# A change to a kernel

A Trainium2 kernel in Tile. Each change is traced through the code before it is run; then its result is given, and at the end why.

## The inputs

From the reference program:

~~~python
D_MODEL = 1024
BATCH = 1
SEQ = 512
DEPTH = 2
GRID_W = 64
CTX_LEN = 256
HEAD_DIM = 64
A_HEADS = 8
A_KV_HEADS = 2
A_WINDOW = 128
A_BLOCK = 128
B_HEADS = 8
NA_ROWS = 8
NA_COLS = 16
QA_W = A_HEADS * HEAD_DIM
KVA_W = A_KV_HEADS * HEAD_DIM
QKVB_W = B_HEADS * HEAD_DIM
EVEN_SPLITS = (QA_W, QA_W + KVA_W, QA_W + 2 * KVA_W, QA_W + 2 * KVA_W + QKVB_W, QA_W + 2 * KVA_W + 2 * QKVB_W)
EVEN_IN = QA_W + 2 * KVA_W + 3 * QKVB_W
EVEN_OUT = (A_HEADS + B_HEADS) * HEAD_DIM
C_HEADS = 16
C_Q_RANK = 384
C_KV_RANK = 256
C_NOPE = 64
C_ROPE = 32
C_V = 64
C_IN = C_Q_RANK + C_KV_RANK + C_ROPE
C_OUT = C_HEADS * C_V
Q_BLOCK = 128
D_FF = 4 * D_MODEL
N_EVEN = (DEPTH + 1) // 2
N_ODD = DEPTH // 2
ROPE_THETA = 10000.0
NORM_EPS = 1e-6
NEG_INF = -1e30
kernel_name = 'hybrid_prefix_dit_block'
~~~

The reference program's inputs, by name, type and shape:

~~~text
x: float32 [1, 512, 1024]
c: float32 [1, 1024]
ctx: float32 [1, 256, 1024]
c_ctx: float32 [1024]
ada_w: float32 [2, 1024, 6144]
ada_b: float32 [2, 6144]
norm_mix: float32 [2, 1024]
norm_mlp: float32 [2, 1024]
mlp_w1: float32 [2, 1024, 4096]
mlp_w2: float32 [2, 4096, 1024]
e_w_in: float32 [1, 1024, 2304]
e_w_out: float32 [1, 1024, 1024]
a_q_norm: float32 [1, 64]
a_k_norm: float32 [1, 64]
a_sink: float32 [1, 8]
b_q_norm: float32 [1, 64]
b_k_norm: float32 [1, 64]
b_rpb: float32 [1, 8, 15, 31]
o_w_in: float32 [1, 1024, 672]
o_qa_norm: float32 [1, 384]
o_kva_norm: float32 [1, 256]
o_w_uq: float32 [1, 384, 1536]
o_w_ukv: float32 [1, 256, 2048]
o_qn_nope: float32 [1, 64]
o_qn_rope: float32 [1, 32]
o_kn_nope: float32 [1, 64]
o_kn_rope: float32 [1, 32]
o_w_out: float32 [1, 1024, 1024]
~~~

## The kernel

This version passes the check below. Parts that the changes do not touch are left out, as marked.

~~~python
from collections import defaultdict
from contextlib import ExitStack
import numpy as np
import concourse.bass as bass
import concourse.tile as tile
from concourse import mybir
from concourse._compat import with_exitstack
F32 = mybir.dt.float32
F32R = mybir.dt.float32r
BF16 = mybir.dt.bfloat16
AF = mybir.ActivationFunctionType
ALU = mybir.AluOpType
AX = mybir.AxisListType
NL = 512
NCX = 256
NT = NL + NCX
EPS = 1e-6
RPB_PAD = 24
SEG = ((0, NL), (NL, NCX))
WCOLS = 1024
UNITS0_OF = {"kva": 0, "qa01": 1, "qa23": 2, "kqb0": 3, "kqb1": 4, "kqb2": 5, "kqb3": 6}
class Clock:
    LAG = {("pe", "act"): 0.2, ("pe", "dve"): 0.2, ("act", "pe"): 0.25, ("dve", "pe"): 0.25, ("pool", "pe"): 0.2,
           ("pool", "dve"): 0.08, ("dma", "pe"): 0.0, (None, "pe"): 0.0}
    def __init__(self):
        self.t = defaultdict(float)
        self._done = defaultdict(lambda: (0.0, None))
        self._used = defaultdict(lambda: (0.0, None))
# ... lines 29 to 39 left out
    def done(self, a, eng="pe"):
# ... lines 41 to 92 left out
class Engine:
    def __init__(self, eng, name, clock):
        self.eng, self.name, self.clock = eng, name, clock
# ... lines 96 to 102 left out
class Ring:
    def __init__(self, clock, pool, tags, shape, dtype=F32):
        self.clock, self.pool, self.shape, self.dtype = clock, pool, shape, dtype
        self.free = [(0.0, t) for t in tags]
        self.held = {}
    def ready(self):
        return min(self.free)[0] if self.free else None
    def need(self, n):
        return Need(self, n)
    def get(self, name, shape=None, dtype=None):
        slot = min(self.free)
        self.free.remove(slot)
        t = self.pool.tile(list(shape or self.shape), dtype or self.dtype, tag=slot[1], bufs=1, name=name)
        self.clock.set_done(t, slot[0], None)
        self.clock.set_used(t, slot[0], None)
        self.held[t.tensor.name] = slot[1]
        return t
    def put(self, t):
        n = t.tensor.name
        self.free.append((self.clock.used(t), self.held.pop(n)))
class Need:
    def __init__(self, ring, n):
        self.ring, self.n = ring, n
# ... lines 126 to 128 left out
class Slots:
    def __init__(self, tiles):
        self.free = list(tiles)
        self.gone = []
    def drop(self, t):
        self.gone.append(t)
        self.free = [f for f in self.free if f is not t]
    def ready(self):
        return 0.0 if self.free else None
    def get(self):
        return self.free.pop(0)
    def put(self, t):
        if not any(t is g for g in self.gone):
            self.free.append(t)
def weave(clock, streams):
    live = []
# ... lines 145 to 212 left out
):
    nc = tc.nc
    ctx.enter_context(tc.manual_schedule())
    ck = Clock()
# ... lines 217 to 223 left out
    wp = ctx.enter_context(tc.tile_pool(name="wp", bufs=1))
    sm = ctx.enter_context(tc.tile_pool(name="sm", bufs=4))
    pp = ctx.enter_context(tc.tile_pool(name="pp", bufs=1, space=bass.MemoryType.PSUM))
# ... lines 227 to 230 left out
    def banks(*ids):
        return Ring(ck, pp, [f"b{i}" for i in ids], [128, 512])
# ... lines 233 to 276 left out
    class Weights:
        def __init__(self, seq):
            self.seq, self.at = seq, 0
            self.raws = ring(wp, "raw", 3, [128, WCOLS])
            self.his = ring(wp, "wh", 3, [128, WCOLS], F32R)
            self.los = ring(wp, "wl", 3, [128, WCOLS], F32R)
            self.loaded, self.split = [], []
            self.spare = 0
# ... lines 285 to 292 left out
        def pump(self, force=False):
            while self.loaded and self.his.ready() is not None and (
                    force or ck.done(self.loaded[0][0]) <= ck.t["pe"]):
# ... lines 296 to 303 left out
        def take(self, name):
            if not self.split:
                self.load()
                self.pump(True)
            w = self.split.pop(0)
            assert w[2] == name, (w[2], name)
            self.pump()
            return w[0:2]
        def release(self, w):
            self.his.put(w[0])
            self.los.put(w[1])
            self.pump()
    def pick(n, psum):
        a = ck.t["act"] + 0.19 + n / 1200
        d = ck.t["dve"] + 0.07 + n / (960 if psum else 1920)
        return act if a < d else dve
    def copy(dst, src, psum=True):
        e = pick(src.free_size(), psum)
        if e is act:
# ... lines 323 to 325 left out
    def pick2(n):
        d = ck.t["dve"] + 0.07 + n / 960
        p = ck.t["pool"] + 0.3 + 2.3 * n / 1000
# ... lines 329 to 332 left out
    def hi_of(dst, src, g=None):
        e = pick(src.free_size(), True)
        if e is act:
            act.activation(dst, src, AF.Copy, scale=1.0 if g is None else g)
        elif g is None:
# ... lines 338 to 340 left out
    def lo_of(dst, src, hi, g=None):
        if g is None:
# ... lines 343 to 345 left out
    def tile8(wt):
        wh, wl = wt
        return lambda k: (wh[:, k * 128:(k + 1) * 128], wl[:, k * 128:(k + 1) * 128])
    def mm3(ps, w, a, first, last):
        wh, wl = w
        ah, al = a
        mm(ps, wh, ah, start=first, stop=False)
        mm(ps, wh, al, start=False, stop=False)
        mm(ps, wl, ah, start=False, stop=last)
    def cols(hl, t0, n):
        h, l = hl
        return lambda k: (h[:, k, t0:t0 + n], l[:, k, t0:t0 + n])
    def gemm(ps, w, a, kt=8):
        for k in range(kt):
            mm3(ps, w(k), a(k), k == 0, k == kt - 1)
    def mm3t(ps, a, w, first, last):
        wh, wl = w
        ah, al = a
        mm(ps, ah, wh, start=first, stop=False)
        mm(ps, ah, wl, start=False, stop=False)
        mm(ps, al, wh, start=False, stop=last)
    UNITS0 = ["kva", "qa01", "qa23"] + [x for i in range(4) for x in (f"kqb{i}", f"vb{i}")]
    seq = []
    for i, u in enumerate(UNITS0):
        if u[0] == "v":
            seq.append((e_w_v[int(u[2])], u))
        else:
            seq += [(e_w_in[UNITS0_OF[u], j], f"{u}_{j}") for j in range(2)]
    seq += [(e_w_out[m], f"eo{m}") for m in range(8)]
    def mlp_seq(layer):
        for c in range(4):
            for f in range(8):
                yield mlp_w1[layer, c * 8 + f], f"w1_{layer}_{c}_{f}"
# ... lines 379 to 388 stand in the diff
    sT = cp.tile([128, 8, 32], F32, name="sT")
    mod = [cp.tile([128, 48, 2], F32, name=f"mod{i}") for i in range(2)]
    def silu():
        dve.memset(sT, 0.0)
        e_c = sm.tile([128, 8, 2], F32, tag="ec", bufs=1, name="e_c")
        act.activation(e_c, cc_sb, AF.Exp, scale=-1.0)
        dve.tensor_scalar(e_c, e_c, 1.0, None, op0=ALU.add)
# ... lines 396 to 398 left out
    def ada_load(ring_, layer, j, e, k):
        raw = ring_.get(f"ada_raw{layer}{j}{e}{k}", [128, 4, 256])
        src = ada_w[layer, k * 128:(k + 1) * 128, j * 2048:(j + 1) * 2048]
# ... lines 402 to 407 left out
    def ada_finish(ps, mring, rows_, layer, j):
        row = rows_.get(f"ada_row{layer}{j}", [128, 512])
        copy(row, ps)
        yield [row, mring]
        pt = mring.get(f"ada_pt{layer}{j}", [128, 4, 128])
# ... lines 413 to 415 left out
        for cond in range(2):
            dve.tensor_tensor(
                mod[layer][:, 16 * j:16 * j + 16, cond].rearrange("p (g c) -> p g c", g=4),
                pt.rearrange("p c (g o) -> p o g c", g=4)[:, cond],
                adab_sb[:, layer, 16 * j:16 * j + 16].rearrange("p (g c) -> p g c", g=4),
                op=ALU.add,
            )
        mring.put(pt)
    def ada_stream(bank, mring, rows_, parts):
        steps = [(layer, j, e, k) for layer, j in parts for e in range(2) for k in range(8)]
        W.spare = 1
        yield [W.raws]
        nxt = ada_load(W.raws, *steps[0])
        ps = None
        for i, (layer, j, e, k) in enumerate(steps):
            raw = nxt
            yield [raw] + ([bank] if ps is None else [])
            if ps is None:
                ps = bank.get(f"ada_ps{layer}{j}")
            ada_mm(ps, e, k, raw)
            W.raws.put(raw)
            if i + 1 < len(steps):
                nxt = ada_load(W.raws, *steps[i + 1])
            if k == 7 and e == 1:
                yield [rows_]
                yield from ada_finish(ps, mring, rows_, layer, j)
                bank.put(ps)
                ps = None
        W.spare = 0
        W.load()
    def coefs(layer, which):
        a = cp.tile([128, 8, 2], F32, name=f"coef{layer}{which}")
        sc = mod[layer][:, 24 * which + 8:24 * which + 16, :]
        for cond in range(2):
            dve.scalar_tensor_tensor(
                a[:, :, cond], sc[:, :, cond], 1.0, norms_sb[:, which, layer, :],
                op0=ALU.add, op1=ALU.mult)
        return a, mod[layer][:, 24 * which:24 * which + 8, :]
    def gate(layer, which):
        return mod[layer][:, 24 * which + 16:24 * which + 24, :]
# ... lines 456 to 471 left out
    def run(g):
        for _ in g:
            pass
# ... lines 475 to 478 left out
    def spread(r, y, t0, n, p=(0, 128)):
        for t in range(n // 128):
            c = t0 // 128 + t
            mm(r[p[0]:p[1], t * 128:(t + 1) * 128], y[:, c:c + 1].to_broadcast([128, p[1] - p[0]]), ident,
               start=True, stop=True, skip_group_check=True)
    class Fold:
        def __init__(self, mring, xt, T, cf, tags, name):
            self.x, self.T, self.cf, self.name, self.mring = xt, T, cf, name, mring
            self.hh = area(tags[0]).tile([128, 8, T + 2], F32R, tag=tags[0], name=f"hh_{name}")
            self.hl = area(tags[1]).tile([128, 8, T + 2], F32R, tag=tags[1], name=f"hl_{name}")
            b = cf[1]
            copy(self.hh[:, :, NL:NL + 2], b, False)
            dve.tensor_tensor(self.hl[:, :, NL:NL + 2], b, self.hh[:, :, NL:NL + 2].bitcast(F32), op=ALU.subtract)
            self.parts = [(0, 0, NL, 0)] + ([(1, NL, NCX, NL + 2)] if T == NT else [])
        def put(self, k):
            a = self.cf[0]
            for si, t0, n, c0 in self.parts:
                act.activation(self.hh[:, k, c0:c0 + n], self.x[:, k, t0:t0 + n], AF.Copy, scale=a[:, k, si:si + 1])
                dve.scalar_tensor_tensor(self.hl[:, k, c0:c0 + n], self.x[:, k, t0:t0 + n], a[:, k, si:si + 1],
                                         self.hh[:, k, c0:c0 + n].bitcast(F32), op0=ALU.mult, op1=ALU.subtract)
            sq = sqs().get(f"nsq_{self.name}{k}")
            act.activation(sq[:, 0:self.T], self.x[:, k, 0:self.T], AF.Square)
            if k == 0:
                self.acc = sq
            elif k < 7:
                pool.tensor_tensor(self.acc[:, 0:self.T], self.acc[:, 0:self.T], sq[:, 0:self.T], op=ALU.add)
                sqs().put(sq)
            else:
                self.last = sq
        def stat(self):
            nb = self.T // 128
            st = self.mring.get(f"nst_{self.name}", [128, 16])
            for i, sq in enumerate((self.acc, self.last)):
                stats(st, sq, i, 2, nb)
                sqs().put(sq)
            box = []
            run(rsq([(st[:, 0:nb], 0, 1.0 / 1024)], nb, self.name, box))
            self.mring.put(st)
            self.r = qgs().get(f"fr_{self.name}")
            return box[0]
        def spread(self, y):
            for si, t0, n, _ in self.parts:
                r = self.mring.get(f"nr_{self.name}{si}")
                spread(r, y, t0, n)
                copy(self.r[:, t0:t0 + n], r[:, 0:n])
                self.mring.put(r)
        def free(self):
            qgs().put(self.r)
        def segs(self):
# ... lines 528 to 530 left out
        def evac(self, ps, seg, dst, box):
            _, _, parts, sh = seg
            if sh is not None:
                b = sm.tile([128, 2], F32, tag="bs", bufs=6, name=f"bs_{ps.tensor.name}")
                dve.tensor_copy(b, ps[:, sh:sh + 2])
                box.append(b)
            for si, t0, n, o in parts:
                dve.tensor_tensor(dst[:, t0:t0 + n], ps[:, o:o + n], self.r[:, t0:t0 + n], op=ALU.mult)
    class Half:
        def __init__(self, name, emit, locs, chunks, dst, ready, sdone=None, vdone=None, sink=None):
            self.name, self.emit, self.locs, self.chunks, self.dst, self.ready = name, emit, locs, chunks, dst, ready
            self.sdone, self.vdone, self.sink = sdone or (lambda: None), vdone or (lambda: None), sink
            self.vready = lambda: True
            self.scored = 0
            self.p = [None, None]
    class LazyV:
        def __init__(self, f):
            self.f = f
        def __getitem__(self, h):
            return self.f(h)
    def scores(halves, S, P, sums, h, turn):
        for i, hf in enumerate(halves):
# ... lines 553 to 586 left out
            S.put(c)
            for s, b, w, _ in loc:
                act.activation(p[:, b, 256:256 + w], s, AF.Exp, bias=nm[:, b:b + 1],
                               accum_out=hf.sums[:, 1, h, b:b + 1])
            for l in ls:
                S.put(l)
# ... lines 593 to 595 left out
            hf.two = bool(loc) or sink is not None
# ... lines 597 to 599 left out
    def values(halves, M, O, P, PT, RB, sums):
        for hf in halves:
# ... lines 602 to 605 left out
            def pv(ci):
                kn, v, b0, nb, _ = hf.chunks[ci]
# ... lines 608 to 611 left out
                PT.put(pts.pop(ci))
            for ci in range(nch):
                kn, v, b0, nb, cs = hf.chunks[ci]
                w = nb * 128
                yield [M, PT] + hf.p
# ... lines 617 to 621 left out
                pts[ci] = PT.get(f"pt_{hf.name}{ci}")
                copy(pts[ci][0:kn, 0:2 * w], pt[0:kn, 0:2 * w])
                M.put(pt)
                if ci == nch - 1:
                    for p in hf.p:
                        P.put(p)
                if ci:
                    yield [pts[ci - 1]] + ([O] if o is None else [])
                    if o is None:
                        o = O.get(f"o_{hf.name}")
# ... lines 632 to 646 left out
            yield [RB]
            rb = RB.get(f"rb_{hf.name}")
# ... lines 649 to 651 left out
            RB.put(rb)
            O.put(o)
            hf.vdone()
    def gemms(jobs, M):
        for job in jobs:
            yield [job.ready]
            yield from job.gemm(M)
            job.done = True
    def preps(jobs, M):
        for job in jobs:
            yield [lambda: job.done or job.early]
            yield from job.prep(M)
            job.prepped = True
    def finishes(jobs, M):
        for job in jobs:
            yield [lambda: job.prepped]
            yield from job.finish(M)
    class Job:
        def __init__(self, name, ready=None):
            self.name, self.ready = name, ready or (lambda: True)
            self.done, self.early, self.prepped = False, False, False
        def prep(self, M):
            yield from ()
    class Wide(Job):
# ... lines 676 to 681 stand in the diff
            w = tile8(wt)
            for i, seg in enumerate(self.segs):
                t0, n = seg[0], seg[1]
                a = cols(self.a, t0, n)
                yield [M, wt[0], wt[1], self.a[0], self.a[1]]
                ps = M.get(f"g_{self.name}{t0}")
                for k in range(8):
                    mm3(ps[:, 0:n], w(k), a(k), k == 0, k == 7)
                    if k < 7:
                        yield []
                if i == len(self.segs) - 1:
                    W.release(wt)
                self.evac(ps, seg)
                M.put(ps)
    GCUTS = [(0, 64), (64, 128), (192, 128), (320, 128), (448, 64), (512, 128), (640, 128)]
    def square(dst, src):
        n = src.free_size()
        if ck.t["act"] + 0.19 + n / 1200 < ck.t["pool"] + 0.3 + 2.3 * n / 1000:
# ... lines 700 to 712 left out
    def mixer0(hh, hl, ap, oT):
        S, O, M, A = banks(0, 1, 2), banks(3), banks(4, 5, 6), banks(7)
        P = ring(ap, "P", 3, [128, 2, 648])
        PT = ring(ap, "PT", 3, [128, 512])
        RB = ring(ap, "rb", 1, [128, 256])
        SU = ring(ap, "su", 3, [128, 2, 2, 2])
        QK = ring(ap, "s", 10, [128, NT], F32R)
        RAW = ring(ap, "ur", 5, [128, 2, 256])
        SQ = ring(ap, "usq", 2, [128, 512])
        VT = ring(ap, "vt", 1, [128, NT])
# ... lines 723 to 736 left out
        jobs, halves, named, finished = [], [], {}, []
        ha = lambda k, b: (hh[:, k, b * 128:(b + 1) * 128], hl[:, k, b * 128:(b + 1) * 128])
        class Unit(Job):
            def __init__(self, name, tiles):
                super().__init__(name)
                self.early = True
                self.tiles = tiles
                self.normed = [t for t in tiles if t[0] != "v"]
                self.cw = 128 * len(self.normed)
                self.r, self.out = [], {}
            def weights(self, wt):
                return lambda k: tuple(x[:, (k % 4) * 256:(k % 4 + 1) * 256] for x in wt[k // 4])
            def gemm(self, M):
                wt = [W.take(f"{self.name}_{j}") for j in range(2)]
                w = self.weights(wt)
                for b in range(3):
                    yield [M, RAW, wt[0][1], wt[1][1]]
                    ps = M.get(f"g_{self.name}{b}", [128, 2, 256])
                    for i in range(2):
                        for k in range(8):
                            mm3t(ps[:, i, :], ha(k, 2 * b + i), w(k), k == 0, k == 7)
                            if b == 2 and i == 1 and k == 3:
                                W.release(wt[0])
                            if k % 2 and not (i == 1 and k == 7):
                                yield []
                    if b == 2:
                        W.release(wt[1])
                    self.evac(b, [ps[:, i, :] for i in range(2)], ps)
                    M.put(ps)
            def evac(self, b, parts, whole=None):
                r = RAW.get(f"ur_{self.name}{b}", [128, 2, self.cw])
                if self.cw == 256 and whole is not None:
                    copy(r, whole)
                elif whole is not None:
                    copy(r, whole[:, :, 0:128])
                    copy(va[:, 2 * b:2 * b + 2, :], whole[:, :, 128:256])
                else:
                    for i, p in enumerate(parts):
                        copy(r[:, i, :], p[:, 0:128])
                        copy(va[:, 2 * b + i, :], p[:, 128:256])
                self.r.append(r)
# ... lines 778 to 838 left out
            def turn(self, x, sn, t, u):
# ... lines 840 to 861 left out
        class V(Wide):
            def __init__(self, i, box):
                super().__init__(f"vb{i}", (hh, hl), SEG)
                self.box = box
            def begin(self):
                yield [VT]
                self.vt = VT.get(f"vt_{self.name}")
            def evac(self, ps, seg):
                t0, n = seg
                if t0 == 0:
                    copy(self.vt[:, 0:NL].rearrange("p (g r j) -> p r g j", g=8, r=8),
                         ps.rearrange("p (r g j) -> p r g j", r=8, g=8))
                else:
                    copy(self.vt[:, t0:t0 + n], ps[:, 0:n])
# ... lines 876 to 896 left out
        def qk(ps, h, q, qc, kd, kl, k0, n, last=True):
# ... lines 898 to 903 left out
        def window_pair(i):
            g = i // 2
            key = ("qa01", "qa23")[i // 2], i % 2
# ... lines 907 to 947 left out
        def na_pair(i):
# ... lines 949 to 951 left out
            class KQ(Unit):
                def gemm(self, M):
                    yield [TO]
                    t = TO.get(f"toep{i}")
                    for r in range(8):
                        o0 = 2 * i * 480 + (7 - r) * 32
                        pool.dma_start(t[r * 16:r * 16 + 16, :], rpb[:, o0:o0 + 736])
                    box["toep"] = t
                    yield from super().gemm(M)
                def prep(self, M):
                    if i == 0:
                        BT.free.append((ck.used(tab), "z1"))
# ... lines 964 to 972 left out
                    yield from super().prep(M)
            jobs.append(KQ(kn_, [("k", 3, None, g_kb, 8), ("q", 2, None, g_qb, 4)]))
            jobs.append(V(i, box))
            kk = lambda h: (named[kn_, 0][h], named[kn_, 0][2])
            q = lambda: named[kn_, 1]
            def cemit(blocks):
                def emit(h, c):
                    for b, n in enumerate(blocks):
                        qk(c[:, b, :], h, q(), n * 128, *kk(h), NL, NCX)
# ... lines 982 to 996 left out
            for f in range(2):
                ns = (2 * f, 2 * f + 1)
                chunks = list(ctxc)
                for c, (c0, kn) in enumerate(((0, 64), (64, 128), (192, 128), (320, 128), (448, 64))):
# ... lines 1001 to 1003 left out
                def dst(o, r, f=f):
                    d = oT[:, 4 + i, 0:NL].rearrange("p (r c j) -> p c r j", r=8, c=4)
# ... lines 1006 to 1010 left out
                halves.append(Half(f"b{i}{f}", cemit(ns), [local(f)], chunks, dst, ready, sdone))
                halves[-1].vready = lambda: vn_ in named
            def dstc(o, r):
                dve.tensor_tensor(oT[:, 4 + i, NL:NT], o, r, op=ALU.mult)
# ... lines 1015 to 1021 left out
            halves.append(Half(f"bc{i}", cemit((4, 5)), [], ctxc, dstc, ready, sdonec, vdonec))
            halves[-1].vready = lambda: vn_ in named
# ... lines 1024 to 1027 left out
        wt = [W.take(f"kva_{j}") for j in range(2)]
        w = kva.weights(wt)
        six = banks(0, 1, 2, 3, 4, 5)
        ps = [six.get(f"g_kva{b}", [128, 256]) for b in range(6)]
        for k in range(8):
            for b in range(6):
                mm3t(ps[b], ha(k, b), w(k), k == 0, k == 7)
        for b in range(3):
            kva.evac(b, [ps[2 * b], ps[2 * b + 1]])
        for x in wt:
            W.release(x)
        kva.done = True
        turn = [0]
# ... lines 1041 to 1047 stand in the diff
        zq = zt[:, 0:1536].rearrange("p (k t) -> p k t", k=3)
        zkv = zt[:, 1536:3072].rearrange("p (k t) -> p k t", k=2)
        rope = zt[:, 3072:4096].rearrange("p (a t) -> p a t", a=2)
        act.dma_start(rope[64:96], rope96_in)
        tab = late.tile([128, 640], F32, tag="rope", name="ropeq")
        act.dma_start(tab, ropeq_in)
        qcos, qsin = tab[:, 0:128].rearrange("p (b d) -> p b d", b=4), tab[:, 128:].rearrange("p (x d) -> p x d", d=32)
        cq = tuple(lr[:, s, 0:1536].rearrange("p (k t) -> p k t", k=3) for s in range(2))
        ckv = tuple(lr[:, s, 1536:3072].rearrange("p (k t) -> p k t", k=2) for s in range(2))
        named, jobs, fins, halves, lateP = {}, [], [], [], {}
        sq_, qg_ = sqs(), qgs()
        R = slice(64, 96)
        a3 = (fold.hh, fold.hl)
        class Low(Wide):
            def __init__(self, name, k, nk, z, dst, gcol, rank, segs, sh):
                super().__init__(name, a3, segs)
                self.k, self.nk, self.z, self.dst, self.gcol, self.rank, self.sh = k, nk, z, dst, gcol, rank, sh
            def begin(self):
                yield [qg_]
                self.t, self.b = qg_.get(f"lt_{self.name}"), []
            def evac(self, ps, seg):
                fold.evac(ps, seg, self.t, self.b)
                z = self.z[:, self.k]
                for si, t0, n, o in seg[2]:
                    act.activation(z[:, t0:t0 + n], self.t[:, t0:t0 + n], AF.Identity, bias=self.b[0][:, si:si + 1])
            def finish(self, M):
                T = self.dst[0].shape[2]
# ... lines 1075 to 1094 left out
                for t0, n in SEG[:1 + (T == NT)]:
                    yield [box[0], M]
                    r = M.get(f"lr_{self.name}{t0}")
                    spread(r, box[0], t0, n)
# ... lines 1099 to 1105 left out
        class Rot(Wide):
            def __init__(self):
                super().__init__("oi5", a3, fold.segs())
            def begin(self):
                yield [qg_]
                self.t, self.b = qg_.get("kr_t"), []
            def evac(self, ps, seg):
                fold.evac(ps, seg, self.t, self.b)
                for si, t0, n, o in seg[2]:
                    act.activation(self.t[R, t0:t0 + n], self.t[R, t0:t0 + n], AF.Identity,
                                   bias=self.b[0][R, si:si + 1])
            def gemm(self, M):
                yield from super().gemm(M)
                fold.free()
                mlapool()
            def finish(self, M):
# ... lines 1122 to 1132 left out
                yield from rsq([(st[:, 0:6], 0, 1.0 / 32)], 6, "kr", box)
                M.put(st)
                yield [M, lambda: len(sq_.free) == 2, sq_]
                pr = M.get("pr_kr")
                mm(pr[R, :], perm9[R, :], kg[R, 0:NL], start=True, stop=True)
                t1, t2 = sq_.get("t1_kr"), sq_.get("t2_kr")
                dve.tensor_tensor(t1[R, 0:NL], pr[R, :], rope[R, 1, :], op=ALU.mult)
                M.put(pr)
                dve.scalar_tensor_tensor(t2[R, 0:NL], kg[R, 0:NL], g_kr[R], rope[R, 0, :], op0=ALU.mult, op1=ALU.mult)
                dve.tensor_tensor(t2[R, 0:NL], t2[R, 0:NL], t1[R, 0:NL], op=ALU.add)
                for t0, n in SEG:
                    yield [M, box[0]]
                    r = M.get(f"r_kr{t0}")
                    spread(r, box[0], t0, n, (64, 96))
                    if t0 == 0:
                        dve.tensor_tensor(t1[R, t0:t0 + n], t2[R, 0:NL], r[R, 0:n], op=ALU.mult)
# ... lines 1149 to 1154 left out
                for j in (0, 4):
                    act.activation(kb[R, j + 1:j + 4, :], kb[R, j:j + 1, :].bitcast(F32).to_broadcast([32, 3, NT]),
                                   AF.Copy)
                sq_.put(t1)
                sq_.put(t2)
                named["kr"] = True
        for k in range(2):
            jobs.append(Low(f"oi{3 + k}", k, 2, zkv, ckv, 10, 256, fold.segs(), {} if k == 0 else jobs[0].sh))
# ... lines 1163 to 1178 stand in the diff
        def out_tile():
            if "o" not in lateP:
                lateP["o"] = late.tile([128, 8, NL], F32, tag="oT1", name="oT1")
            return lateP["o"]
        class SlotView:
            def __init__(self, key):
                self.key = key
            @property
            def free(self):
                return lateP[self.key].free if lateP else []
            def ready(self):
                return lateP[self.key].ready() if lateP else None
            def get(self, name=None, shape=None):
# ... lines 1192 to 1211 stand in the diff
                elif self.i == 6:
                    VS.drop(lent[0])
                yield [qg_, VS]
                self.raw = qg_.get(f"kr_{self.name}", [128, 6, 128])
                self.box["v"] = VS.get()
                wt = W.take(self.name)
                for b in range(3):
                    yield [M, wt[0], wt[1], ckv[0], ckv[1]]
                    ps = M.get(f"g_{self.name}{b}", [128, 2, 256])
                    for i in range(2):
                        for k in range(2):
                            mm3t(ps[:, i, :], tok(ckv, k, 2 * b + i),
                                 tuple(x[:, k * 256:(k + 1) * 256] for x in wt), k == 0, k == 1)
                        if i == 0:
                            yield []
                    if b == 2 and self.i % 2:
                        W.release(wt)
# ... lines 1229 to 1231 left out
                wts["kv"] = wt
# ... lines 1233 to 1246 left out
            def finish(self, M):
                raw = self.raw
                yield [lambda: len(KS.free) >= 2, raw]
                kts = [KS.get(), KS.get()]
                for t0, n, bs in ((0, NL, range(4)), (NL, NCX, range(4, 6))):
# ... lines 1252 to 1254 left out
                        pe.transpose(ps[:, b * 128 - t0:b * 128 - t0 + 128], raw[:, b, :], ident)
                    for h in range(2):
                        p = slice(64 * h, 64 * h + 64)
                        hi_of(kts[h][0][0:64, t0:t0 + n], ps[p, 0:n], g_kn[p])
                        lo_of(kts[h][1][0:64, t0:t0 + n], ps[p, 0:n], kts[h][0][0:64, t0:t0 + n], g_kn[p])
                    M.put(ps)
                qg_.put(raw)
# ... lines 1262 to 1268 stand in the diff
                w2, w01 = wts["kv"], W.take(self.name)
                ws = [tuple(x[:, k * 384:(k + 1) * 384] for x in w01) for k in range(2)]
                ws.append(tuple(x[:, 512:896] for x in w2))
                for b in range(4):
                    yield [M, w01[0], w01[1], cq[0], cq[1]] + ([qg_] if b % 2 == 0 else [])
                    if b % 2 == 0:
                        self.raw.append(qg_.get(f"qr_{self.name}{b}", [128, 2, 384]))
                    ps = M.get(f"g_{self.name}{b}", [128, 384])
# ... lines 1277 to 1280 left out
                    if b == 3:
                        W.release(w2)
                        W.release(w01)
                    copy(self.raw[b // 2][:, b % 2, :], ps)
                    M.put(ps)
            def prep(self, M):
                hd = lambda r: r.rearrange("p b (h d) -> p (b h) d", d=96)
                ss = sm.tile([128, 32], F32, tag="ssq", bufs=2, name=f"ss_{self.name}")
                for b, raw in enumerate(self.raw):
# ... lines 1290 to 1300 left out
                for b, raw in enumerate(self.raw):
# ... lines 1302 to 1312 left out
            def out(self, p, M):
                qs = []
                for h in range(2):
                    yield [Q, M] + self.raw
                    q = Q.get()
# ... lines 1318 to 1328 left out
                        qg_.put(r)
        class Second(Job):
            def __init__(self, uq):
                super().__init__(uq.name + "b")
                self.uq, self.done, self.prepped = uq, True, True
            def finish(self, M):
                yield from self.uq.out(1, M)
# ... lines 1336 to 1343 stand in the diff
                kh, kl = box["k"][h]
                qh, ql = box["q"][h]
                for j, (a, b) in enumerate(((qh, kh), (qh, kl), (ql, kh))):
                    mm(ps, a[:, n * 128:n * 128 + 128], b[:, k0:k0 + w], start=j == 0, stop=j == 2,
                       skip_group_check=True)
            def cemit(f):
                def emit(h, c):
                    for b in range(2):
                        qk(h, c[:, b, :], 2 * f + b, NL, NCX)
                return emit
            def local(n):
                def emit(h, s):
                    qk(h, s, n, 0, NL)
                    return [(s, n % 2, NL, None)]
                return emit
            ready = lambda: "k" in box and "q" in box and "kr" in named
            vs = lambda c: LazyV(lambda h: box["v"][:, c // 2, c % 2, 64 * h:64 * h + 64])
            for f in range(2):
# ... lines 1362 to 1365 left out
                def sdone(f=f):
                    if f == 1:
                        for q in box["q"]:
                            Q.put(q)
                        for k in box["k"]:
                            KS.put(k)
                def vdone(f=f):
                    if f == 1:
                        VS.put(box["v"])
                halves.append(Half(f"c{i}{f}", cemit(f), [local(2 * f), local(2 * f + 1)], chunks, dst, ready, sdone,
                                   vdone))
# ... lines 1377 to 1383 stand in the diff
                                 op0=ALU.mult, op1=ALU.add)
    def out_proj(M, o, xt, g, segs, name, fold, order):
        for m in range(8):
            wt = W.take(f"{name}{m}")
            w = tile8(wt)
            pss = []
            for si, (t0, n) in enumerate(segs):
                ps = M.get(f"ps_{name}{m}{si}")
                a = cols(o, t0, n)
                for i, k in enumerate(order):
                    mm3(ps[:, 0:n], w(k), a(k), i == 0, i == 7)
                pss.append(ps)
            W.release(wt)
            for si, (t0, n) in enumerate(segs):
                add_res(xt, m, pss[si], g, t0, n, si)
                M.put(pss[si])
            fold.put(m)
    def mlp(M, layer, fold, xt, g, tags, side, nxt):
        T = fold.T
        segs = SEG[:1 + (T == NT)]
# ... lines 1404 to 1411 stand in the diff
            uh = area(tags[0]).tile([128, 8, T], F32R, tag=tags[0], name=f"uh{layer}{c}")
            ul = area(tags[1]).tile([128, 8, T], F32R, tag=tags[1], name=f"ul{layer}{c}")
            for f in range(8):
                first = c == 0 and f == 0
                name = f"{layer}_{c}_{f}"
                wt = W.take(f"w1_{name}")
                w = tile8(wt)
                box = []
                pss = []
                for seg in fold.segs():
                    ps = M.get(f"p1_{name}{seg[0]}")
                    a = cols((fold.hh, fold.hl), seg[0], seg[1])
                    for k in range(7 if first else 8):
                        mm3(ps[:, 0:seg[1]], w(k), a(k), k == 0, k == 7)
                    pss.append((ps, seg, a))
                if first:
                    y = fold.stat()
                    for ps, seg, a in pss:
                        mm3(ps[:, 0:seg[1]], w(7), a(7), False, True)
                    fold.spread(y)
                W.release(wt)
                r = qgs().get(f"r_{name}")
                for ps, seg, _ in pss:
                    fold.evac(ps, seg, r, box)
                    M.put(ps)
                    for si, t0, n, o in seg[2]:
                        act.activation(r[:, t0:t0 + n], r[:, t0:t0 + n], AF.Relu, bias=box[0][:, si:si + 1])
# ... lines 1439 to 1441 left out
                split(uh[:, f, 0:T], ul[:, f, 0:T], u[:, 0:T])
                sqs().put(u)
                along()
            if c == 3:
                fold.free()
            for m in range(8):
                wt = W.take(f"w2_{layer}_{c}_{m}")
                w = tile8(wt)
# ... lines 1450 to 1460 stand in the diff
                    M.put(pss[si])
                if c == 3:
                    if nxt is None:
                        sp.dma_start(out[m * 128:(m + 1) * 128, :], xt[:, m, 0:NL])
                    else:
                        nf.put(m)
                along()
        return nf
    hh = big.tile([128, 8, NT], F32R, tag="A", name="hh_a0")
    hl = big.tile([128, 8, NT], F32R, tag="B", name="hl_a0")
    allb = banks(0, 1, 2, 3, 4, 5, 6)
    with tc.tile_pool(name="az", bufs=1) as az:
        azr = Ring(ck, az, [f"az{i}" for i in range(16)], [128, 1024])
        azq = Ring(ck, az, [f"aq{i}" for i in range(3)], [128, NT])
        raws = [[ada_load(azr, 0, 0, e, k) for k in range(8)] for e in range(2)]
        W.load()
# ... lines 1477 to 1492 left out
        for t0, n in SEG:
            r = allb.get(f"nr_a0{t0}")
            spread(r, box[0], t0, n)
            rs.append(r)
        for k in range(8):
            for r, (t0, n) in zip(rs, SEG):
# ... lines 1499 to 1508 left out
        for k in range(8):
            for si, (t0, n) in enumerate(SEG):
                dve.tensor_scalar(x_sb[:, k, t0:t0 + n], x_sb[:, k, t0:t0 + n], a[:, k, si:si + 1], b[:, k, si:si + 1],
# ... lines 1512 to 1515 left out
    oT = big.tile([128, 8, NT], F32, tag="x", name="oT")
    ORDER = list(range(8))
    with tc.tile_pool(name="at0", bufs=1) as ap0:
        mixer0(hh, hl, ap0, oT)
    late = ctx.enter_context(tc.tile_pool(name="late", bufs=1))
    oh = big.tile([128, 8, NT], F32R, tag="A", name="oh0")
    ol = big.tile([128, 8, NT], F32R, tag="B", name="ol0")
    for k in ORDER:
        split(oh[:, k, :], ol[:, k, :], oT[:, k, :])
    x1 = big.tile([128, 8, NT], F32, tag="x", name="x1")
    for k in range(0, 8, 2):
        sp.dma_start(x1[:, k:k + 2, 0:NL], xv[:, k:k + 2])
        sp.dma_start(x1[:, k:k + 2, NL:NT], cv[:, k:k + 2])
    M = banks(0, 1, 2, 3, 4, 5, 6)
    fold = Fold(M, x1, NT, coefs(0, 1), ("C", "D"), "m0")
    out_proj(M, (oh, ol), x1, gate(0, 0), SEG, "eo", fold, ORDER)
# ... lines 1532 to 1539 stand in the diff
    for k in range(8):
        split(oh1[:, k, :], ol1[:, k, :], oT1[:, k, :])
    M = banks(0, 1, 2, 3, 4, 5, 6, 7)
    fold = Fold(M, x1, NL, coefs(1, 1), ("B", "D"), "m1")
    out_proj(M, (oh1, ol1), x1, gate(1, 0), SEG[:1], "oo", fold, list(range(8)))
    mlp(M, 1, fold, x1, gate(1, 1), ("A", "oT1"), None, None)
def _constants():
    f = np.float32
# ... lines 1548 to 1551 left out
    t = np.arange(NL)
    row, col = t // 64, t % 64
    def table(dim):
        half = dim // 4
        inv = (f(10000.0) ** (-np.arange(half, dtype=f) / f(half))).astype(f)
        c, s = np.zeros((dim, NL), f), np.zeros((dim, NL), f)
        for p, pos in enumerate((row, col)):
# ... lines 1559 to 1590 left out
def _layout(i):
# ... lines 1592 to 1609 left out
    kr = i["o_kn_rope"][0]
    cols = [two(i["a_q_norm"][0]), two(i["a_k_norm"][0]), two(i["b_q_norm"][0]), two(i["b_k_norm"][0]),
            two(i["o_kn_nope"][0]), pad(np.concatenate([i["o_qn_nope"][0], i["o_qn_rope"][0]])),
            np.concatenate([kr, kr, kr, kr])]
    cols += list(i["o_qa_norm"][0].reshape(3, 128)) + list(i["o_kva_norm"][0].reshape(2, 128))
    d["gains"] = np.stack(cols, 1)
# ... lines 1616 to 1619 left out
    w = i["o_w_in"][0]
    d["o_w_in"] = _tiles(np.concatenate([w[:, 0:640], w[:, 576:672], w[:, 576:608]], 1))
    ukv = i["o_w_ukv"][0].reshape(256, 16, 2, 64)
    kv = np.concatenate([_tiles(ukv[:, :, s].reshape(256, 1024)) for s in range(2)], 3).reshape(8, 128, 512)
    uq = _tiles(i["o_w_uq"][0], 384).reshape(4, 128, 1152)
    d["o_w_qkv"] = np.concatenate([kv[0::2], uq[:, :, 768:], uq[:, :, 0:768], kv[1::2]], 2)
# ... lines 1626 to 1646 left out
~~~

## The check

Each version is built for the chip and then run in the instruction-level simulator with its race detector on. The run must end, and the outputs must be finite and agree with the reference within bounds. A version can fail by a data race, a semaphore race, a deadlock, NaN or inf, wrong values, a read of memory that it has not written, or a refusal by the build. The simulator fills memory that was never written with NaN and refuses most reads of bytes that still belong to an earlier tile. Tile gives a tile its slot at its first write; tiles of one tag take their slots in the order in which the code first writes them, while other ready work may be reordered; a deadlock over slots is found when the kernel is built. The race detector takes semaphore waits and drains, with what follows from them, as order. Queue order serves between TensorE's matmuls and transposes, except in the row-tile case below; on another engine it does not order a compute instruction's write after an earlier compute instruction's read, whatever the distance. It also counts as data races, when nothing orders them, two engines on one PSUM bank and 32-partition quadrant, reads included; two matmuls from different row tiles of one tiling mode into one bank and quadrant; and two Pool instructions in which different Q7 cores both read or both write the same 16 partitions, the cores being counted from each operand's start partition. A wait on an engine's compute instruction covers its earlier compute instructions. Most reads of SBUF or PSUM bytes last written under another tensor's name are refused, padding included.

## Change 1, to the kernel above

~~~diff
--- before.py
+++ after.py
@@ -379,10 +379,10 @@
             for m in range(8):
                 yield mlp_w2[layer, c, m], f"w2_{layer}_{c}_{m}"
     seq += list(mlp_seq(0))
-    seq += [(o_w_in[t], f"oi{t}") for t in (3, 4, 0, 1, 2, 5)]
+    seq += [(o_w_in[t], f"oi{t}") for t in (3, 4, 0, 1, 2)]
     for i in range(4):
-        seq += [(o_w_qkv[i, :, 0:896], f"kv{2 * i}"), (o_w_qkv[i, :, 896:1664], f"uq{i}"),
-                (o_w_qkv[i, :, 1664:2176], f"kv{2 * i + 1}")]
+        seq += [(o_w_qkv[i, :, 0:896], f"kv{2 * i}")] + ([(o_w_in[5], "oi5")] if i == 0 else [])
+        seq += [(o_w_qkv[i, :, 896:1664], f"uq{i}"), (o_w_qkv[i, :, 1664:2176], f"kv{2 * i + 1}")]
     seq += [(o_w_out[m], f"oo{m}") for m in range(8)]
     seq += list(mlp_seq(1))
     W = Weights(seq)
@@ -676,6 +676,28 @@
         def __init__(self, name, a, segs, ready=None):
             super().__init__(name, ready)
             self.a, self.segs = a, segs
+        def first(self, M, fold):
+            for _ in self.begin():
+                pass
+            wt = W.take(self.name)
+            w = tile8(wt)
+            pss = []
+            for seg in self.segs:
+                ps = M.get(f"g_{self.name}{seg[0]}")
+                a = cols(self.a, seg[0], seg[1])
+                for k in range(7):
+                    mm3(ps[:, 0:seg[1]], w(k), a(k), k == 0, False)
+                pss.append((ps, seg, a))
+            fold.mring = M
+            y = fold.stat()
+            for ps, seg, a in pss:
+                mm3(ps[:, 0:seg[1]], w(7), a(7), False, True)
+            W.release(wt)
+            fold.spread(y)
+            for ps, seg, a in pss:
+                self.evac(ps, seg)
+                M.put(ps)
+            self.done = True
         def gemm(self, M):
             yield from self.begin()
             wt = W.take(self.name)
@@ -1041,7 +1063,13 @@
         weave(ck, [values(halves, M, O, P, PT, RB, SU), scores(halves, S, P, SU, 0, turn), scores(halves, S, P, SU, 1, turn), finishes(jobs, M), preps(jobs, M),
                    ada_stream(A, M, PT, [(0, 1), (0, 2)]), gemms(jobs[1:], M)])
     def mixer1(fold):
-        S, O, M = banks(0, 1, 2, 4), banks(3), banks(5, 6, 7)
+        S, O, M = banks(), banks(), banks(0, 1, 2, 3, 4, 5, 6, 7)
+        def hand_over():
+            yield [lambda: bool(lateP), M.need(4)]
+            for r in (S, S, S, O):
+                slot = min(M.free)
+                M.free.remove(slot)
+                r.free.append(slot)
         lr = big.tile([128, 2, 3072], F32R, tag="A", name="lr")
         kb = big.tile([128, 8, NT], F32R, tag="B", name="kb")
         zt = late.tile([128, 4096], F32, tag="oT1", name="zt")
@@ -1163,16 +1191,14 @@
         lat_segs = [(256, 258, [(0, 256, 256, 0)], 256), (0, 256, [(0, 0, 256, 0)], None)]
         for k in range(3):
             jobs.append(Low(f"oi{k}", k, 3, zq, cq, 7, 384, lat_segs, {} if k == 0 else jobs[2].sh))
-        jobs.append(Rot())
         fins += jobs
+        VS = Slots([late.tile([128, 3, 2, 128], F32, tag="V", name="V0")] +
+                   [fold.x[:, 3 * j:3 * j + 3, NL:NT].rearrange("p k (c m) -> p k c m", c=2) for j in range(2)])
         KS = Slots([(kb[0:96, j], kb[0:96, 4 + j]) for j in range(4)])
         def mlapool():
             pc = late.tile([128, 6 * NT + 1536], F32, tag="C", name="P1")
             pd = late.tile([128, 4096], F32R, tag="D", name="D1")
             lateP["P"] = Slots([pc[:, j * 2 * NT:(j + 1) * 2 * NT].rearrange("p (b t) -> p b t", b=2) for j in range(3)])
-            vs_ = [late.tile([128, 3, 2, 128], F32, tag=f"V{j}", name=f"V{j}") for j in range(1)]
-            vs_ += [fold.x[:, 3 * j:3 * j + 3, NL:NT].rearrange("p k (c m) -> p k c m", c=2) for j in range(2)]
-            lateP["V"] = Slots(vs_)
             lateP["Q"] = Slots([(pd[0:96, j * 1024:j * 1024 + 512], pd[0:96, j * 1024 + 512:(j + 1) * 1024])
                                 for j in range(4)])
             lateP["PT"] = Slots([pc[:, 6 * NT + j * 512:6 * NT + (j + 1) * 512] for j in range(3)])
@@ -1192,20 +1218,19 @@
                 return lateP[self.key].get()
             def put(self, t):
                 lateP[self.key].put(t)
-            def drop(self, t):
-                lateP[self.key].drop(t)
         lent = []
-        P, PT, Q, VS = (SlotView(k) for k in ("P", "PT", "Q", "V"))
+        P, PT, Q = (SlotView(k) for k in ("P", "PT", "Q"))
         RB = ring(late, "rb", 1, [128, 256])
         SU = ring(late, "su", 3, [128, 2, 2, 2])
         wts = {}
         tok = lambda a, k, b: (a[0][:, k, b * 128:(b + 1) * 128], a[1][:, k, b * 128:(b + 1) * 128])
         class KV(Job):
             def __init__(self, i, box):
-                super().__init__(f"kv{i}", lambda: "oi4" in named and bool(lateP))
+                super().__init__(f"kv{i}", lambda: "oi4" in named)
                 self.i, self.box = i, box
             def gemm(self, M):
                 if self.i == 2:
+                    yield [lambda: "kr" in named]
                     lent.append(out_tile().rearrange("p k t -> p (k t)")[:, 6 * NL:6 * NL + NT].rearrange(
                         "p (k c m) -> p k c m", k=3, c=2))
                     VS.put(lent[0])
@@ -1262,7 +1287,7 @@
                 self.box["k"] = kts
         class UQ(Job):
             def __init__(self, i, boxes):
-                super().__init__(f"uq{i}", lambda: "oi2" in named and bool(lateP))
+                super().__init__(f"uq{i}", lambda: "oi2" in named)
                 self.i, self.boxes = i, boxes
                 self.raw = []
             def gemm(self, M):
@@ -1336,8 +1361,10 @@
         boxes = [{} for _ in range(8)]
         for i in range(0, 8, 2):
             trio = [KV(i, boxes[i]), UQ(i // 2, boxes[i:i + 2]), KV(i + 1, boxes[i + 1])]
+            if i == 0:
+                trio.insert(1, Rot())
             jobs += trio
-            fins += trio + [Second(trio[1])]
+            fins += trio + [Second(trio[-2])]
         def pair(i):
             box = boxes[i]
             def qk(h, ps, n, k0, w):
@@ -1377,7 +1404,9 @@
         for i in range(8):
             pair(i)
         turn = [0]
-        weave(ck, [values(halves, M, O, P, PT, RB, SU), scores(halves, S, P, SU, 0, turn), scores(halves, S, P, SU, 1, turn), finishes(fins, M), preps(jobs, M), gemms(jobs, M)])
+        jobs[0].first(M, fold)
+        weave(ck, [hand_over(), values(halves, M, O, P, PT, RB, SU), scores(halves, S, P, SU, 0, turn),
+                   scores(halves, S, P, SU, 1, turn), finishes(fins, M), preps(jobs, M), gemms(jobs[1:], M)])
         return lateP["o"]
     def add_res(xt, m, ps, g, t0, n, si):
         dve.scalar_tensor_tensor(xt[:, m, t0:t0 + n], ps[:, 0:n], g[:, m, si:si + 1], xt[:, m, t0:t0 + n],
@@ -1404,8 +1433,8 @@
         step = [0]
         def along():
             step[0] += 1
-            while side is not None and step[0] >= 1.2:
-                step[0] -= 1.2
+            while side is not None and step[0] >= 0.9:
+                step[0] -= 0.9
                 next(side, None)
         nf = None
         for c in range(4):
@@ -1450,11 +1479,12 @@
                 if c == 3 and m == 0 and nxt is not None:
                     run(side)
                     nf = nxt()
-                pss = []
-                for si, (t0, n) in enumerate(segs):
-                    ps = M.get(f"p2_{layer}{c}{m}{si}")
-                    gemm(ps[:, 0:n], w, cols((uh, ul), t0, n))
-                    pss.append(ps)
+                pss = [M.get(f"p2_{layer}{c}{m}{si}") for si in range(len(segs))]
+                u2 = [cols((uh, ul), t0, n) for t0, n in segs]
+                for ks in (range(7), (7,)):
+                    for ps, u, (t0, n) in zip(pss, u2, segs):
+                        for k in ks:
+                            mm3(ps[:, 0:n], w(k), u(k), k == 0, k == 7)
                 W.release(wt)
                 for si, (t0, n) in enumerate(segs):
                     add_res(xt, m, pss[si], g, t0, n, si)
@@ -1532,8 +1562,6 @@
     side = ada_stream(banks(7), M, qgs(), [(1, 0), (1, 1), (1, 2)])
     fold = mlp(M, 0, fold, x1, gate(0, 1), ("A", "B"), side,
                lambda: Fold(M, x1, NT, coefs(1, 0), ("C", "D"), "a1"))
-    y = fold.stat()
-    fold.spread(y)
     oT1 = mixer1(fold)
     oh1 = big.tile([128, 8, NL], F32R, tag="A", name="oh1")
     ol1 = late.tile([128, 8, NL], F32R, tag="C", name="ol1")
~~~

### Trace

1. The hunks in order.
- seq: `oi5` leaves the low-rank group and follows `kv0`; touches the W take order and rings `raw`, `wh`, `wl`.
- `Wide.first`: new; holds k=7 back, runs `fold.stat()` and `fold.spread` on ring M.
- mixer1 banks: S and O start empty, M holds b0 to b7, `hand_over` moves four tags.
- `Rot()` leaves the early jobs; VS is built at once from tag "V" and views of `fold.x`.
- `SlotView.drop` is removed; KV ready loses `lateP`; KV2 gains a wait on "kr".
- UQ ready loses `lateP`.
- Rot is inserted after KV0; `Second(trio[-2])`.
- The weave gains `hand_over`; `jobs[0].first` runs before it.
- `along` step 1.2 becomes 0.9.
- w2 matmuls are reordered over the `p2_` banks.
- `fold.stat()` and `fold.spread(y)` leave the top level.

2. Does the take order match `assert w[2] == name`? Jobs are oi3, oi4, oi0, oi1, oi2, kv0, oi5, uq0, kv1, kv2, uq1, kv3 and so on. Only even KVs have a printed `W.release` (`self.i % 2` releases odd ones inside KV, even ones are released as `w2` in UQ). The seq gives oi3, oi4, oi0, oi1, oi2, kv0, oi5, uq0, kv1, kv2. `first` takes oi3, `gemms(jobs[1:])` takes the rest. The names agree. `jobs[2].sh` is still oi0. `trio[-2]` is UQ for [KV0, Rot, UQ, KV1] and for [KV, UQ, KV].

3. Do three `wh` slots suffice? kv0 is held until UQ0 runs `W.release(w2)`. Rot takes oi5 and releases it at its last segment. uq0 is then taken. At most two are held plus one prefetched, which is three. `wts["kv"]` is set by KV0 and Rot does not touch it, so UQ0 reads kv0's tile.

4. `first` on oi3. `begin` takes `self.t` from `qg_` (one slot). Each segment gets its own bank with `start=True` at k=0 and no stop until `mm3(..., w(7), a(7), False, True)`. Between them `st = self.mring.get` takes another tag of the same ring, since `fold.mring = M`. The Trainium skill (PSUM — Partial Sum Buffer) states that a first matmul clears the written-bits only over the bank holding its output, so the `stats` matmuls in another bank leave the open groups intact. `stat` takes `self.r` as a second `qg_` slot. `spread` writes `self.r` over 0:512 and 512:768 before `self.evac` reads it. Banks in use: the segments, `st`, one `nr_` tile, below eight. `hh` and `hl` are complete because `nf.put(7)` ran in mlp.

5. Are banks reused safely across rings? M is a fresh Ring over tags b0 to b7 with `bufs=1`. All old tiles were returned in mlp before mixer1. `hand_over` removes slots only from `M.free`, after `M.need(4)`, so no held tile loses its tag. Result: S 3, O 1, M 4, against 4, 1, 3 before. Can M reach four free? mixer0 runs `scores` with three S banks, and the mixer1 demand is one context tile plus two locals of 512 columns, which is three per head, with two score streams. The lines that request them (553 to 586) are left out. An empty `S.free` makes `ready()` return None, so score streams wait until the hand-over.

6. Moved Rot: who needs `lateP`? `mlapool()` runs at the end of Rot's gemm. KV0 runs before it, and its gemm uses `qg_`, VS, `ckv`, M and the `kv0` weight tiles, nothing from `lateP`. VS exists already. UQ0's gemm follows Rot in the sequential `gemms` stream, so `lateP` is set. `UQ.out` waits on Q through `SlotView.ready`. Halves need "kr", which follows Rot. Tags C and D (`fold.hh`, `fold.hl`) are overwritten only after Rot's matmuls are traced, and every Low gemm is earlier.

7. `qg_` pressure, the new hazard. `fold.r` is now held until Rot ends, while KV0 takes `self.raw`. Rot's `begin` needs another slot. The Low `self.t` tiles are released in left-out lines. KV0's finish releases raw by `qg_.put(raw)` and needs only KS, M and its prep, with the Low finishes before it in `fins`, none waiting on Rot. The ring size of `qgs()` is not printed. After `fold.free()`, holders include `kr_t` and two UQ raws, and KV0's raw until its finish; Rot's finish precedes UQ's in `fins` and depends on neither UQ raw. KV1's raw waits until a slot returns. The printed lines give no cycle.

8. `kb` writes. KV0's finish now precedes Rot's. It writes `kts[h][0][0:64, ...]`, Rot writes `kb[R, ...]` with R = 64:96. The partitions are disjoint within one tile, and `qk` reads 0:96 only after both "k" and "kr" are set. `kb` has tag B, whose earlier tile `ul` was last read in mlp. No unwritten row is read.

9. The `oT1` tag. `zt` holds `zq`, `zkv` and `rope`; `out_tile()` takes the same tag. Rot's finish reads `rope[R, 1, :]` and `rope[R, 0, :]` now later than before. KV2 lends a view of `out_tile()`, and `yield [lambda: "kr" in named]` stands before it; `named["kr"] = True` is the last line of Rot's finish. `zq` and `zkv` readers are the Low finishes, earlier in `fins`. The other writer, the half's `dst`, needs "kr" through `ready`. Can the wait be met? Rot's finish needs M, two `sq_` slots and KV0's finish, none of which needs KV2. The first write of oT1 therefore follows every traced read of `zt`.

10. VS views of `fold.x`. KV0 gets V0, the first slot, allocated in `late` with tag "V" in place of "V0", same size. Later slots overwrite `x1[:, 0:6, 512:768]`, whose last readers are `fold.put` in mlp; they are the same tile, so Tile tracks the order. `VS.drop` now calls `Slots.drop` directly. The ropeq `tab` is unchanged.

11. `along` at 0.9. ada_stream has 48 steps and somewhat more yields. 64 calls give about 71 advances, so the stream may end before `run(side)`; `next(side, None)` tolerates that. Some calls advance twice. Trips: call 1 leaves 0.1, call 9 reaches about 1.8 and may advance twice. Each step does `W.raws.put(raw)` before the next `ada_load`, so the raw count is unchanged. `row` may be held across one yield on `qgs()` and the call sites hold nothing new. `mod[1]` is finished earlier, before `coefs(1, 0)`.

12. w2 reorder. Layer 0: ps0 k=0..6, ps1 k=0..6, ps0 k=7, ps1 k=7, in two separate banks, start at k=0, stop at k=7. Each sum has all eight terms. Layer 1 has one segment. The comprehension's `u` rebinding is harmless, since `u` is assigned anew in the f loop.

13. Weighing. No printed line gives a certain fault. The open points are build-time stalls resting on left-out code: three S banks and the `qg_` size. The riskiest new access is the oT1 write over `zt` while `rope` is read late, closed by `yield [lambda: "kr" in named]`. The version is expected to pass.

Verdict before the run: it passes the check (chance of passing: 77 in 100).

### Result

The version passed the check.

## Why change 1 passed

A near version deadlocked:

~~~text
DeadlockException: Deadlock detected!
Tile raw_oi5_9737 (needed by I-9738, InstDMACopy from kernel.py::99) is waiting for a slot of tag 'raw1' of pool 'wp' (bufs=1); all of that tag's slots are held by raw_oi1_9510.
Tile nst_a1_9702 (needed by I-9703, InstMatmult from kernel.py::99) is waiting for a slot of tag 'b5' of pool 'pp' (bufs=1); all of that tag's slots are held by g_oi3512_9658.
If the tiles on a line above must be live at the same time, raise bufs= for their tag or give some of them another tag.
  line 1664, in kernel: with tile.TileContext(nc) as tc:
~~~

From that version to this one:

~~~diff
--- before.py
+++ after.py
@@ -689,4 +689,5 @@
                     mm3(ps[:, 0:seg[1]], w(k), a(k), k == 0, False)
                 pss.append((ps, seg, a))
+            fold.mring = M
             y = fold.stat()
             for ps, seg, a in pss:
@@ -1063,5 +1064,11 @@
                    ada_stream(A, M, PT, [(0, 1), (0, 2)]), gemms(jobs[1:], M)])
     def mixer1(fold):
-        S, O, M = banks(0, 1, 2, 4), banks(3), banks(5, 6, 7)
+        S, O, M = banks(), banks(), banks(0, 1, 2, 3, 4, 5, 6, 7)
+        def hand_over():
+            yield [lambda: bool(lateP), M.need(4)]
+            for r in (S, S, S, O):
+                slot = min(M.free)
+                M.free.remove(slot)
+                r.free.append(slot)
         lr = big.tile([128, 2, 3072], F32R, tag="A", name="lr")
         kb = big.tile([128, 8, NT], F32R, tag="B", name="kb")
@@ -1399,5 +1406,5 @@
         turn = [0]
         jobs[0].first(M, fold)
-        weave(ck, [values(halves, M, O, P, PT, RB, SU), scores(halves, S, P, SU, 0, turn),
+        weave(ck, [hand_over(), values(halves, M, O, P, PT, RB, SU), scores(halves, S, P, SU, 0, turn),
                    scores(halves, S, P, SU, 1, turn), finishes(fins, M), preps(jobs, M), gemms(jobs[1:], M)])
         return lateP["o"]
~~~

The most fragile place was `Wide.first`. It holds the `g_oi3…` banks open while `fold.stat()` asks for one more bank. The fold was built with the ring `M = banks(0, 1, 2, 3, 4, 5, 6)` of the layer-0 code, and `Ring.get` picks a tag only from its own `self.free`. Two rings over the same tags do not see each other's holdings.

The rule comes from the code and the message: each tag has `bufs=1`, so a second tile of a tag waits until the first is released.

In the near version `first` took its banks from `banks(5, 6, 7)`, while `st = self.mring.get(f"nst_{self.name}", [128, 16])` still used the old ring and chose b5. The message shows `nst_a1_9702` waiting for 'b5', held by `g_oi3512_9658`. That tile is freed only after `self.evac`, which needs `fold.spread(y)`, which needs `stat`. The `raw_oi5_9737` line is likely downstream of this stall. The build found the cycle, so no program was produced.

`fold.mring = M` closes it: `nst_a1` and the `nr_` tiles come from the ring that holds the open banks, so they get other tags. With b0 to b7 in M there is room. `hand_over` moves tags only out of `M.free`. In the original kernel, `stat` and `spread` ran before `mixer1` opened any bank. `fold.mring = M` alone is not run.

On a chip. No chip run of this version is shown, and a pass in the simulator leaves that open.

The trace in hindsight. Step 4 decided it: "takes another tag of the same ring, since `fold.mring = M`".

Step 2 is false in "Only even KVs have a printed `W.release`": odd KVs release inside KV under `self.i % 2`, even ones as `w2` in UQ. Step 11 counts the wrong calls in "64 calls give about 71 advances, so the stream may end before `run(side)`": `run(side)` stands at `c == 3 and m == 0`, so only 56 calls of `along()` precede it, which give about 62 advances. Its 48 steps and the sum of about 1.8 at call 9 stand. Step 12 misplaces the rebinding of `u`: it is made by the loop `for ps, u, (t0, n) in zip(pss, u2, segs)`, not by a comprehension.

Steps 5, 7 and 11 rested on left-out lines. The pass settles three S banks and the `qgs()` size for this build.

To carry over. When a helper that allocates from a stored ring is moved inside a region that holds `bufs=1` PSUM tags from another ring, check that both allocations come from one free list or that the two rings have no tag in common. Otherwise the helper can pick a held tag whose release depends on the helper's own result.
